# A change to a kernel

A Trainium2 kernel in Tile. Each change is traced through the code before it is run; then its result is given, and at the end why.

## The inputs

From the reference program:

~~~python
D_MODEL = 1024
BATCH = 1
SEQ = 1024
DEPTH = 1
CHUNK = 64
D_MIX = D_MODEL
D_MLSTM = D_MIX // 2
D_POOL = D_MIX - D_MLSTM
N_MLSTM_HEADS = 4
HEAD_DIM = D_MLSTM // N_MLSTM_HEADS
POOL_WINDOWS = (2, 4, 8, 16)
N_POOL_GROUPS = len(POOL_WINDOWS)
POOL_GROUP_DIM = D_POOL // N_POOL_GROUPS
CONV_WIDTH = 4
D_FF = 4 * D_MODEL
OFF_Q = 0
OFF_K = OFF_Q + D_MLSTM
OFF_V = OFF_K + D_MLSTM
OFF_G = OFF_V + D_MLSTM
OFF_O = OFF_G + 2 * N_MLSTM_HEADS
OFF_P = OFF_O + D_MLSTM
D_IN = OFF_P + D_POOL
ALPHA = (2.0 * DEPTH) ** 0.25
BETA = (8.0 * DEPTH) ** -0.25
LN_EPS = 1e-5
kernel_name = "hymba_mlstm_multiscale_pool_deepnorm"
_first_inputs = setup_inputs
_narrow_inputs = setup_inputs
~~~

The reference program's inputs, by name, type and shape:

~~~text
x: float32 [1, 1024, 1024]
w_in: float32 [1, 1024, 2568]
b_gate: float32 [1, 8]
w_conv: float32 [1, 4, 1024]
hn_g: float32 [1, 512]
w_pool: float32 [1, 4, 128, 128]
pool_scale: float32 [1, 512]
w_out: float32 [1, 1024, 1024]
ln1_g: float32 [1, 1024]
ln1_b: float32 [1, 1024]
w_ff1: float32 [1, 1024, 4096]
w_ff2: float32 [1, 4096, 1024]
ln2_g: float32 [1, 1024]
ln2_b: float32 [1, 1024]
~~~

## The kernel

This version passes the check below. Parts that the changes do not touch are left out, as marked.

~~~python
import math
from contextlib import ExitStack
import concourse.bass as bass
import concourse.tile as tile
from concourse import mybir
from concourse._compat import with_exitstack
from concourse.masks import make_identity
F32 = mybir.dt.float32
F32R = mybir.dt.float32r
I32 = mybir.dt.int32
AF = mybir.ActivationFunctionType
ALU = mybir.AluOpType
P = 128
ALPHA = 2.0 ** 0.25
EPS = 1e-5
NEG = -1.0e30
@with_exitstack
def trunk_layer(ctx: ExitStack, tc: tile.TileContext, x, w_in, b_gate, w_conv, hn_g,
                w_pool, pool_scale, w_out, ln1_g, ln1_b, w_ff1, w_ff2, ln2_g, ln2_b, out):
    nc = tc.nc
    pe, act, dve, pool, sp = nc.tensor, nc.scalar, nc.vector, nc.gpsimd, nc.sync
    x, out = x[0], out[0]
    w_in, b_gate, w_conv, hn_g = w_in[0], b_gate[0:1], w_conv[0], hn_g[0:1]
    w_pool, pool_scale, w_out = w_pool[0], pool_scale[0], w_out[0]
    w_ff1, w_ff2 = w_ff1[0], w_ff2[0]
    S, D = x.shape
    DFF = w_ff1.shape[1]
    KB = D // P
    NH = 4
    HT = 512
    TT = HT // P
    OQ, OK, OV, OO, OP = 0, 512, 1024, 1544, 2056
    const = ctx.enter_context(tc.tile_pool(name="const", bufs=1))
    wp = ctx.enter_context(tc.tile_pool(name="wp", bufs=14))
    rawp = ctx.enter_context(tc.tile_pool(name="rawp", bufs=6))
    zp = ctx.enter_context(tc.tile_pool(name="zp", bufs=8))
    small = ctx.enter_context(tc.tile_pool(name="small", bufs=2))
    ps_mm = ctx.enter_context(tc.tile_pool(name="ps_mm", bufs=4, space=bass.MemoryType.PSUM))
    ps_ml = ctx.enter_context(tc.tile_pool(name="ps_ml", bufs=2, space=bass.MemoryType.PSUM))
    ps_tr = ctx.enter_context(tc.tile_pool(name="ps_tr", bufs=2, space=bass.MemoryType.PSUM))
    dram = ctx.enter_context(tc.tile_pool(name="dram", bufs=2, space=bass.MemoryType.DRAM))
    early = ExitStack()
    bigp = early.enter_context(tc.tile_pool(name="bigp", bufs=42))
    cnt = [0]
    anchor, opened = [None], [None]
    def nm(s):
        cnt[0] += 1
        return f"{s}_{cnt[0]}"
    def big(shape, dt=F32, name="b"):
        return bigp.tile(shape, dt, tag="big", name=nm(name))
    def sml(shape, tag, bufs=2):
        return small.tile(shape, F32, tag=tag, name=nm(tag), bufs=bufs)
    def mmps(shape):
        return ps_mm.tile(shape, F32, tag="mm", name=nm("mm"))
    def mlps(shape):
        return ps_ml.tile(shape, F32, tag="ml", name=nm("ml"))
    def trps(shape):
        return ps_tr.tile(shape, F32, tag="tr", name=nm("tr"))
    def split(hi, lo, src):
        cast = act.copy(hi, src)
        dve.tensor_tensor(lo, src, hi.bitcast(F32), ALU.subtract)
        return cast
    def after(ins, anchor, wait=False):
        tc.add_manual_dep(
            ins.ins, anchor.ins.name,
            mybir.DependencyInfo(mybir.DependencyClass.Sync if wait else mybir.DependencyClass.NoSync, mybir.DependencyReason.DATA),
            reason="start of the load")
    def wpiece(src, n):
        raw = rawp.tile([P, 2, n], F32, tag="raw", name=nm("raw"))
        sp.dma_start(raw, src)
        hi = wp.tile([P, 2, n], F32R, tag="w", name=nm("whi"))
        lo = wp.tile([P, 2, n], F32R, tag="w", name=nm("wlo"))
        after(split(hi, lo, raw), opened[0])
        return hi, lo
    def wcols(w, c0, n):
        ps = []
        for i in range(KB // 2):
            src = w[2 * i * P:2 * (i + 1) * P, c0:c0 + n].rearrange("(two p) c -> p two c", p=P)
            ps.append(wpiece(src, n))
        return ps
    def mm3(ps, lh, ll, rh, rl, start, stop, grow=False):
        pe.matmul(ps, lhsT=lh, rhs=rh, start=start, stop=False, skip_group_check=grow)
        pe.matmul(ps, lhsT=lh, rhs=rl, start=False, stop=False, skip_group_check=grow)
        return pe.matmul(ps, lhsT=ll, rhs=rh, start=False, stop=stop, skip_group_check=grow)
    clock = [0]
    tasks = []
    def later(lag, fn):
        tasks.append((clock[0] + lag, len(tasks), fn))
    def tick(n=1):
        for _ in range(n):
            clock[0] += 1
            while True:
                due = [t for t in tasks if t is not None and t[0] <= clock[0]]
                if not due:
                    break
                t = min(due)
                tasks[t[1]] = None
                t[2]()
    ident = const.tile([P, P], F32, name="ident")
    make_identity(nc, ident)
    ones = const.tile([1, P], F32, name="ones")
    pool.memset(ones, 1.0)
    zcol = const.tile([16, 1], F32, name="zcol")
    pool.memset(zcol, 0.0)
    tri = const.tile([P, P], F32, name="tri")
    pool.memset(tri, 1.0)
    pool.affine_select(out=tri, in_=tri, pattern=[[1, P]], compare_op=ALU.is_ge, fill=0.0,
                       base=0, channel_multiplier=-1)
    mask = const.tile([P, P], F32, name="mask")
    pool.memset(mask, 0.0)
    pool.affine_select(out=mask, in_=mask, pattern=[[1, P]], compare_op=ALU.is_ge, fill=NEG,
                       base=0, channel_multiplier=-1)
    rcnt = const.tile([P, 16], F32, name="rcnt")
    for t in range(16):
        pool.memset(rcnt[:, t:t + 1], 1.0 / (t + 1))
    xraw = {}
    def load_x(jp, hc, parts=1):
        raw = rawp.tile([P, 2, 512], F32, tag="raw", name=nm("xraw"))
        n = 2 // parts
        for i in range(0, 2, n):
            sp.dma_start(raw[:, i:i + n, :], x[(2 * jp + i) * P:(2 * jp + i + n) * P, hc * 512:(hc + 1) * 512]
                         .rearrange("(two p) c -> p two c", p=P))
        xraw[jp, hc] = raw
    xT = {}
    def xT_alloc(hf):
        for kb in range(KB):
            if hf == 0:
                t = zp.tile([P, 2, HT], F32R, tag="z", name=nm("xT"))
            elif kb < 3:
                t = wp.tile([P, 2, HT], F32R, tag="w", name=nm("xT"))
            elif kb < 4:
                t = rawp.tile([P, 2, HT], F32R, tag="raw", name=nm("xT"))
            else:
                xT[hf, kb] = (big([P, HT], F32R, "xTh"), big([P, HT], F32R, "xTl"))
                continue
            xT[hf, kb] = (t[:, 0, :], t[:, 1, :])
    def x_turn(hf, j, kp, ps, b):
        raw = xraw[hf * 2 + j, kp // 2]
        for a in range(2):
            kc = (2 * kp + a) % 4
            pe.transpose(ps[:, a, b, :], raw[:, b, kc * P:(kc + 1) * P], ident)
    def x_split(hf, j, kp, ps):
        for a in range(2):
            hi, lo = xT[hf, 2 * kp + a]
            last = split(hi[:, 2 * j * P:(2 * j + 2) * P], lo[:, 2 * j * P:(2 * j + 2) * P],
                         ps[:, a].rearrange("p b t -> p (b t)"))
        return last
    def x_transpose(hf, j, hc):
        for kp in range(2 * hc, 2 * hc + 2):
            ps = trps([P, 2, 2, P])
            for b in range(2):
                x_turn(hf, j, kp, ps, b)
            last = x_split(hf, j, kp, ps)
        return last
    def first_block():
        raws, w = [], []
        load_x(0, 0, 2)
        for i in range(KB // 2):
            raw = rawp.tile([P, 2, 512], F32, tag="raw", name=nm("raw"))
# ... lines 160 to 169 left out
            w.append(tuple(wp.tile([P, 2, 512], F32R, tag="w", name=nm("w")) for _ in range(2)))
            if i == 1:
                load_x(0, 1)
        def w_split(kb):
            i, e = divmod(kb, 2)
            split(w[i][0][:, e], w[i][1][:, e], raws[i][:, e])
        pss = [mmps([P, 512]) for _ in range(2)]
        def rows(kb):
            wh, wl = w[kb // 2]
            for j, ps in enumerate(pss):
                s = slice(j * P, (j + 1) * P)
                anchor[0] = mm3(ps, xT[0, kb][0][:, s], xT[0, kb][1][:, s],
                                wh[:, kb % 2, :], wl[:, kb % 2, :], kb == 0, kb == KB - 1)
        idle = mmps([P, P])
        def spin(n):
            for _ in range(n):
                pe.matmul(idle, lhsT=ident, rhs=ident, start=True, stop=True)
        spin(6)
        turned = [trps([P, 2, 2, P]), mlps([P, 2, 2, P])]
        for b in range(2):
            for kp in range(2):
# ... lines 191 to 195 left out
        for kb in (1, 2, 3):
            w_split(kb)
        rows(0)
        rows(1)
        ps = [trps([P, 2, 2, P]) for _ in range(2)]
        for kp in range(2):
            for b in range(2):
# ... lines 203 to 207 left out
        rows(3)
        for kb in range(4, KB):
            if kb in (5, 6):
                w_split(kb)
# ... lines 212 to 214 left out
            if kb == 5:
                load_small()
            elif kb > 5:
                opened[0] = x_transpose(0, 1, kb - 6)
        return w, pss
    epsc = const.tile([P, 1], F32, name="epsc")
    pool.memset(epsc, EPS)
    bg = const.tile([P, 8], F32, name="bg")
    hng = big([P, 512], name="hng")
    prow = big([36, P], name="prow")
    pcol = const.tile([P, 36], F32, name="pcol")
    wpl = big([P, 4, P], name="wpl")
    wph, wpll = big([P, 4, P], F32R, "wph"), big([P, 4, P], F32R, "wpll")
    def load_small():
        for t, src in ((hng, hn_g.to_broadcast([P, 512])),
                       (prow[0:32, :], w_conv.rearrange("j (b p) -> (j b) p", p=P)),
                       (prow[32:36, :], pool_scale.rearrange("(b p) -> b p", p=P)),
                       (wpl, w_pool.rearrange("g c d -> c g d")),
                       (bg, b_gate.to_broadcast([P, 8]))):
            after(pool.dma_start(t, src), anchor[0], True)
    def small_parameters():
        ps = trps([P, 36])
        pe.transpose(ps, prow, ident[:36, :36])
        dve.tensor_copy(pcol, ps)
        split(wph, wpll, wpl)
    qkc = const.tile([P, 8, 3], F32, name="qkc")
    pc = const.tile([P, 4, 15], F32, name="pc")
    pool.memset(qkc, 0.0)
    pool.memset(pc, 0.0)
    mst = const.tile([1, 4], F32, name="mst")
    pool.memset(mst, 0.0)
    og, v1, qT, kT, gt, yTp, yTm = {}, {}, {}, {}, {}, {}, {}
    def o_evac(c, ps):
        if c < TT:
            og[c] = big([P, 512], name="og")
        else:
            if c % 2 == 0:
                og["pair"] = zp.tile([P, 2, 512], F32, tag="z", name=nm("og"))
            og[c] = og["pair"][:, c % 2, :]
        src = ps
        if c >= TT:
            act.copy(og[c], ps)
            src = og[c]
        def gate():
            after(act.activation(og[c], src, AF.Sigmoid), opened[0])
            pool.tensor_tensor(og[c], og[c], hng, ALU.mult)
        if c < TT:
            gate()
        else:
            later(6, gate)
    def proj_o(hf):
        if hf == 0:
            xT_alloc(0)
            with tc.manual_schedule(engines={mybir.EngineType.Activation, mybir.EngineType.DVE,
                                             mybir.EngineType.PE}):
                w, first = first_block()
        else:
            w, first = wcols(w_in, OO, 512), None
        for jp in range(TT // 2):
            js = (2 * jp, 2 * jp + 1)
            pss = first if hf == 0 and jp == 0 else [mmps([P, 512]) for _ in js]
            for kb in range(KB if pss is not first else 0):
                wh, wl = w[kb // 2]
                for j, ps in zip(js, pss):
                    s = slice(j * P, (j + 1) * P)
                    anchor[0] = mm3(ps, xT[hf, kb][0][:, s], xT[hf, kb][1][:, s],
                                    wh[:, kb % 2, :], wl[:, kb % 2, :], kb == 0, kb == KB - 1)
                if kb == 3:
                    tick()
            for j, ps in zip(js, pss):
                o_evac(hf * TT + j, ps)
            tick()
    def proj_vg(hf):
        w = wcols(w_in, OV, 520)
        gt[hf] = sml([P, TT, 8], "gt")
        for j in range(TT):
            c = hf * TT + j
            s = slice(j * P, (j + 1) * P)
# ... lines 293 to 306 left out
    def chan_mm(hf, w, cbs):
        pss = [mmps([P, HT]) for _ in cbs]
        for kb in range(KB):
            wh, wl = w[kb // 2]
            for cb, ps in zip(cbs, pss):
                s = slice(cb * P, (cb + 1) * P)
                anchor[0] = mm3(ps, wh[:, kb % 2, s], wl[:, kb % 2, s], xT[hf, kb][0], xT[hf, kb][1],
                                kb == 0, kb == KB - 1)
            if kb == 3:
                tick()
        return pss
    def proj_qk(hf, which, w=None):
        w = w or wcols(w_in, (OQ, OK)[which], 512)
        dst = (qT, kT)[which]
        for j in range(TT):
            c = hf * TT + j
            if hf == 0:
                dst[c] = big([P, 4, P], name="qk")
            else:
                if which == 1:
                    qT["pair", c] = zp.tile([P, 2, 4, P], F32, tag="z", name=nm("qk"))
                dst[c] = qT["pair", c][:, which]
        for cp in (0, 2):
            for cb, ps in zip((cp, cp + 1), chan_mm(hf, w, (cp, cp + 1))):
                b = 4 * which + cb
                u = big([P, HT + 3], name="u")
                dve.tensor_copy(u[:, 0:3], qkc[:, b, :])
                act.copy(u[:, 3:], ps)
                if hf == 0:
                    dve.tensor_copy(qkc[:, b, :], u[:, HT:HT + 3])
                a = big([P, HT], name="cv")
                dve.tensor_scalar(a, u[:, 0:HT], pcol[:, b:b + 1], None, op0=ALU.mult)
                for j in range(1, 4):
                    dve.scalar_tensor_tensor(a, u[:, j:j + HT], pcol[:, 8 * j + b:8 * j + b + 1], a,
                                             op0=ALU.mult, op1=ALU.add)
                for j in range(TT):
                    act.activation(dst[hf * TT + j][:, cb, :], a[:, j * P:(j + 1) * P], AF.Silu)
            tick()
        return w
# ... lines 346 to 373 left out
    def pool_map(hf, g, dh, dl):
        yp = mlps([P, HT])
        mm3(yp, wph[:, g, :], wpll[:, g, :], dh, dl, True, True)
        sc = pcol[:, 32 + g:33 + g]
        yh, yl = big([P, HT], F32R, "yph"), big([P, HT], F32R, "ypl")
        act.activation(yh, yp, AF.Copy, scale=sc)
        dve.scalar_tensor_tensor(yl, yp, sc, yh.bitcast(F32), op0=ALU.mult, op1=ALU.subtract)
        yTp[hf, g] = (yh, yl)
    def proj_p(hf):
        w = wcols(w_in, OP, 512)
        for gp in (0, 2):
            for g, ps in zip((gp, gp + 1), chan_mm(hf, w, (gp, gp + 1))):
                d = pool_mean(hf, g, ps)
                later(4, lambda g=g, d=d: pool_map(hf, g, *d))
            tick()
    G = {}
    def gates_stages(hf):
# ... lines 391 to 448 left out
        gs = big([16, 2, P], name="g_gs")
# ... lines 450 to 460 left out
        dr = dram.tile([2, 16, P], F32, tag="bounce", name=nm("bounce"))
        act.dma_start(dr.rearrange("a r t -> r a t"), gs)
        G[hf] = dict(so=so, ep=ep, b=ab, thr=thr, dr=dr)
    def gates(hf):
        st = gates_stages(hf)
        for lag in (0, 2, 3, 5, 6, 8):
            later(lag, lambda: next(st, None))
# ... lines 468 to 473 left out
        for _ in range(3):
# ... lines 475 to 481 left out
    C = big([P, 4, 129], name="C")
    def mlstm_stages(c):
        hf, j = divmod(c, TT)
# ... lines 485 to 497 left out
        ps = mlps([P, 4, P])
# ... lines 499 to 503 left out
        if not last:
# ... lines 505 to 509 left out
            vs = big([P, 4, 129], name="vs")
            pool.tensor_tensor(vs, v, g["ep"][:, 4 * j:4 * j + 4].unsqueeze(2).to_broadcast([P, 4, 129]),
                               ALU.mult)
        yield
        o = big([P, 4, 129], name="o")
        for hp in range(2):
            po = mlps([P, 2, 129])
            for i in range(2):
                h = 2 * hp + i
                if c:
                    pe.matmul(po[:, i, :], lhsT=si[:, h, :], rhs=C[:, h, :], start=True, stop=False)
                pe.matmul(po[:, i, :], lhsT=ng[:, h, :], rhs=v[:, h, :], start=(c == 0), stop=True)
            act.copy(o[:, 2 * hp:2 * hp + 2, :], po)
        if not last:
            for hp in range(2):
                pcl = mlps([P, 2, 129])
                for i in range(2):
                    h = 2 * hp + i
                    pe.matmul(pcl[:, i, :], lhsT=kt[:, h, :], rhs=vs[:, h, :], start=True, stop=True)
                if c == 0:
                    dve.tensor_copy(C[:, 2 * hp:2 * hp + 2, :], pcl)
                else:
                    for i in range(2):
                        h = 2 * hp + i
                        dve.scalar_tensor_tensor(C[:, h, :], C[:, h, :],
                                                 g["so"][:, 4 * j + h:4 * j + h + 1], pcl[:, i, :],
                                                 op0=ALU.mult, op1=ALU.add)
        r, st, mv, w = sml([P, 4], "n_r"), sml([P, 4, 6], "n_st"), sml([P, 4, 2], "n_mv"), sml([P, 4], "n_w")
        den = o[:, :, 128]
        dve.scalar_tensor_tensor(r, den, -1.0, den, op0=ALU.mult, op1=ALU.max)
        dve.tensor_tensor(r, r, g["thr"][:, 4 * j:4 * j + 4], ALU.max)
        dve.reciprocal(r, r)
        for h in range(4):
            dve.bn_stats(st[:, h, :], o[:, h, 0:128])
            dve.bn_aggr(mv[:, h, :], st[:, h, :])
        dve.tensor_tensor(w, mv[:, :, 1], r, ALU.mult)
        dve.tensor_tensor(w, w, r, ALU.mult)
        w = rsqrt_eps(w, 4)
        dve.tensor_tensor(w, w, r, ALU.mult)
        y = big([P, 4, P], name="y")
        for h in range(4):
            dve.tensor_scalar(y[:, h, :], o[:, h, 0:128], mv[:, h, 0:1], w[:, h:h + 1],
                              op0=ALU.subtract, op1=ALU.mult)
        dve.tensor_tensor(y.rearrange("p h d -> p (h d)"), y.rearrange("p h d -> p (h d)"), og[c], ALU.mult)
        yield
        pt = trps([P, 4, P])
        for h in range(4):
            pe.transpose(pt[:, h, :], y[:, h, :], ident)
        yh, yl = big([P, 4, P], F32R, "ymh"), big([P, 4, P], F32R, "yml")
        split(yh, yl, pt)
        yTm[c] = (yh, yl)
    def mlstm(hf):
        for i in range(TT):
            st = mlstm_stages(hf * TT + i)
            for lag in (max(2 * i - 2, 0), 2 * i + (i == 0), 2 * i + 2, min(2 * i + 5, 10)):
                later(lag, lambda st=st: next(st, None))
    def ln_stats(t, n, tag):
        return sml([P, n, 2, 6], f"{tag}_st{n}"), sml([P, n, 2], f"{tag}_mv{n}")
    def ln_rsqrt(v, n):
        s, w, t = (sml([P, n], f"l{n}_{i}") for i in "swt")
        act.activation(s, v, AF.Sqrt, bias=epsc)
        dve.tensor_scalar(w, v, EPS, -0.5, op0=ALU.add, op1=ALU.mult)
        dve.reciprocal(s, s)
        if n == 1:
            dve.scalar_tensor_tensor(t, s, s, w, op0=ALU.mult, op1=ALU.mult)
        else:
            dve.tensor_tensor(t, s, s, ALU.mult)
            dve.tensor_tensor(t, t, w, ALU.mult)
        dve.scalar_tensor_tensor(s, t, 1.5, s, op0=ALU.add, op1=ALU.mult)
        return s
    def ln_apply(zt, mv, i, r, gs, b):
        shift = sml([P, 1], "l_sh", 4)
        dve.scalar_tensor_tensor(shift, mv[:, i, 0:1], -1.0, r, op0=ALU.mult, op1=ALU.mult)
        act.activation(zt, zt, AF.Identity, scale=r, bias=shift)
        if len(gs) == 1:
            dve.tensor_tensor(zt, zt, gs[0], ALU.mult)
        else:
            for e in range(2):
                dve.tensor_tensor(zt[:, e, :], zt[:, e, :], gs[e], ALU.mult)
        pool.dma_start(zt.rearrange("p e c -> p (e c)"), b.to_broadcast([P, 1024]), accum_op=ALU.add)
    z = {}
    zt, ln1 = {}, {}
    def out_proj(e, gs):
        w = wcols(w_out, e * 512, 512)
        if e == 1:
            first_weights()
        for cp in range(0, S // P, 2):
            xr = rawp.tile([P, 2, 512], F32, tag="raw", name=nm("xres"))
            sp.dma_start(xr, x[cp * P:(cp + 2) * P, e * 512:(e + 1) * 512].rearrange("(two p) c -> p two c", p=P))
            pss = [mmps([P, 512]) for _ in range(2)]
            for n, kb in enumerate((4, 5, 6, 7, 0, 1, 2, 3)):
                wh, wl = w[kb // 2]
                for c, ps in zip((cp, cp + 1), pss):
                    hf, j = divmod(c, TT)
                    if kb >= 4:
                        lh, ll = (t[:, j * P:(j + 1) * P] for t in yTp[hf, kb - 4])
                    else:
                        lh, ll = (t[:, kb, :] for t in yTm[c])
                    mm3(ps, lh, ll, wh[:, kb % 2, :], wl[:, kb % 2, :], n == 0, n == KB - 1)
                if n == 3:
                    tick()
            if e == 0:
                ln1[cp] = (small.tile([P, 2, 2, 6], F32, tag="l1_st", name=nm("l1_st"), bufs=4),
                           sml([P, 2, 2], "l1_mv"))
            st, mv = ln1[cp]
            for i, ps in enumerate(pss):
                c = cp + i
                if e == 0:
                    zt[c] = zp.tile([P, 2, 512], F32, tag="z", name=nm("z"))
                    for d in range(2):
                        z[c, d] = zt[c][:, d, :]
                dve.scalar_tensor_tensor(z[c, e], xr[:, i, :], ALPHA, ps, op0=ALU.mult, op1=ALU.add)
                dve.bn_stats(st[:, i, e, :], z[c, e])
            if e == 1:
                for i in range(2):
                    dve.bn_aggr(mv[:, i, :], st[:, i])
                late = cp % TT == 2
                if late:
                    for i, d in ((0, 0), (0, 1), (1, 0), (1, 1)):
                        zs = z[cp + i, d]
                        dve.scalar_tensor_tensor(zs, zs, mv[:, i, 0:1], gs[d], op0=ALU.subtract, op1=ALU.mult)
                r = ln_rsqrt(mv[:, :, 1], 2)
                for i in range(2):
                    if late:
                        for d in range(2):
                            zs = z[cp + i, d]
                            dve.scalar_tensor_tensor(zs, zs, r[:, i:i + 1], gs[2 + d], op0=ALU.mult, op1=ALU.add)
                    else:
                        ln_apply(zt[cp + i], mv, i, r[:, i:i + 1], gs[:2], ln1_b)
            if e == 1 and cp % TT == 2:
                x1_later(cp // TT)
            tick()
    xq = {}
    def x1_transpose(hf, kbs, alloc):
        for kb in kbs:
            if kb % 2 == 0:
                xq[kb // 4, hf, kb % 4 // 2] = alloc()
            t = xq[kb // 4, hf, kb % 4 // 2]
            ps = trps([P, TT, P])
            for j in range(TT):
                pe.transpose(ps[:, j, :], z[hf * TT + j, kb // 4][:, (kb % 4) * P:(kb % 4 + 1) * P], ident)
            act.copy(t[:, kb % 2, :], ps.rearrange("p j t -> p (j t)"))
    def x_second(j):
        for hc in range(2):
            load_x(2 + j, hc)
        if j == 0:
            xT_alloc(1)
        later(1, lambda: x_transpose(1, j, 0))
        later(1, lambda: x_transpose(1, j, 1))
    def rawt(name):
        return rawp.tile([P, 2, 512], F32, tag="raw", name=nm(name))
    def x1_later(hf):
        if hf == 0:
            for i, lag in enumerate((3, 3, 4, 4)):
                later(lag, lambda i=i: x1_transpose(0, (2 * i, 2 * i + 1), lambda: rawt("x1")))
            later(4, first_tokens)
            later(5, lambda: first_weights(2))
    def quad(name="q"):
        return fq.tile([P, 2, 512], F32, tag="q", name=nm(name))
    def opnd(t, last=False):
        pl, tag = (fq, "q") if last else (wp, "w")
        hi = pl.tile([P, 2, 512], F32R, tag=tag, name=nm("oh"))
        lo = pl.tile([P, 2, 512], F32R, tag=tag, name=nm("ol"))
        split(hi, lo, t)
        return hi, lo
    NR = DFF // 1024
    C2 = range(2)
    flip = [0]
    def aux():
        flip[0] ^= 1
        return (mlps, trps)[flip[0]]([P, 512])
    banks = [lambda: mmps([P, 512]), aux]
    def product(L, R, ps, first, outer="k", ms=range(4)):
        steps = [(p, kk) for p in C2 for kk in C2]
        its = [(s, m) for s in steps for m in ms] if outer == "k" else \
            [(s, m) for m in ms for s in steps]
        for (p, kk), m in its:
            s = slice(m * P, (m + 1) * P)
            anchor[0] = mm3(ps[m], L[p][0][:, kk, s], L[p][1][:, kk, s], R[p][0][:, kk, :], R[p][1][:, kk, :],
                            first and p == 0 and kk == 0, p == 1 and kk == 1, not first)
    WQ1 = {1: ((0, 0),), 7: ((0, 0), (1, 0)), 5: ((1, 0), (1, 1)), 6: ((1, 0), (1, 1), (0, 0)),
           3: ((1, 0), (1, 1), (0, 0), (0, 1)), 2: ((0, 1),), 4: ((1, 1),)}
    WQ2 = {1: ((0, 0),), 5: ((0, 0), (0, 1)), 6: ((0, 0), (0, 1), (1, 1)),
           4: ((0, 0), (0, 1), (1, 1), (1, 0)), 3: ((1, 1),), 7: ((1, 1), (0, 1)), 2: ((1, 0),)}
    def w_source(r, ph, q, p):
        if ph == 0:
            f, k = q
            return w_ff1[k * 512 + p * 256:k * 512 + (p + 1) * 256,
                         r * 1024 + f * 512:r * 1024 + (f + 1) * 512].rearrange("(two p) c -> p two c", p=P)
        f, d = q
        r0 = r * 1024 + f * 512 + p * 256
        return w_ff2[r0:r0 + 256, d * 512:(d + 1) * 512].rearrange("(two p) c -> p two c", p=P)
    grown = {}
    def weights(r, ph, i):
        parts = (WQ1, WQ2)[ph][i]
        for p in C2:
            t, have = grown.pop((r, ph, parts[:-1], p), (None, 0)) if len(parts) > 1 else (None, 0)
            if t is None:
                t = quad("w")
                sp.dma_start(t, w_source(r, ph, parts[0], p))
                have = 1
            for q in parts[have:]:
                pool.dma_start(t, w_source(r, ph, q, p), accum_op=ALU.add)
            grown[r, ph, parts, p] = (t, len(parts))
    def operands(r, ph, i, last=False):
        return [opnd(grown[r, ph, (WQ1, WQ2)[ph][i], p][0], last) for p in C2]
    ORDER = ((1, 5, 6, 3, 7, 2, 4), (1, 2, 5, 6, 3, 7, 4))
    CHAIN = {1: 0, 6: 0, 7: 0, 4: 0, 2: 1, 5: 1, 3: 1}
    FIRST = (1, 2, 5)
    jobs = [(r, ph, i) for r in range(NR) for ph in C2
            for i in ORDER[(r, ph) in ((0, 0), (NR - 1, 1))]]
    xs = {}
    xt = {}
    XSRC = {1: (0, 0), 2: (1, 0), 6: (0, 0), 5: "t1", 7: (0, 1), 3: (1, 1), 4: (1, 0)}
    def x_sums(i, p):
        b11, b12, b21, b22 = (xq.get((k, t, p)) for k in C2 for t in C2)
        if i == 5:
            xt[p] = rawt("xt")
            dve.tensor_tensor(xt[p], b11, b12, ALU.subtract)
        elif i == 6:
            dve.scalar_tensor_tensor(b11, xt[p], -1.0, b22, op0=ALU.mult, op1=ALU.subtract)
        elif i == 7:
            dve.tensor_tensor(b12, b22, b12, ALU.subtract)
        elif i == 4:
            dve.scalar_tensor_tensor(b21, b11, -1.0, b21, op0=ALU.mult, op1=ALU.subtract)
    def x_right(r, i):
        res = []
        for p in C2:
            if r == 0:
                x_sums(i, p)
                t = xt[p] if i == 5 else xq[(*XSRC[i], p)]
                res.append(opnd(t))
                d = dram.tile([P, 2, 512], F32, tag=f"xs{i}{p}", name=nm("xs"), bufs=1)
                pool.dma_start(d, t)
                xs[i, p] = d
            else:
                t = rawt("xs")
                after(sp.dma_start(t, xs[i, p]), anchor[0])
                res.append(opnd(t))
        return res
    H = {}
    def h_left(i, last):
        res = []
        for p in C2:
            if i == 5:
                H["s", p] = quad("hs")
                dve.tensor_tensor(H["s", p], H[1, 0, p], H[1, 1, p], ALU.subtract)
                dve.tensor_tensor(H[1, 0, p], H[0, 0, p], H[1, 0, p], ALU.subtract)
            elif i == 6:
                dve.tensor_tensor(H[0, 0, p], H["s", p], H[0, 0, p], ALU.subtract)
            elif i == 3:
                dve.tensor_tensor(H["s", p], H[0, 0, p], H[0, 1, p], ALU.add)
            key = {1: (0, 0), 5: "s", 6: (0, 0), 3: "s", 7: (1, 0), 2: (0, 1), 4: (1, 1)}[i]
            res.append(opnd(H["s", p] if key == "s" else H[(*key, p)], last))
        return res
    firsts = {}
    def first_weights(i=1):
        firsts[i] = []
        for p in C2:
            t = rawt("w")
            sp.dma_start(t, w_source(0, 0, WQ1[i][0], p))
            firsts[i].append(opnd(t))
    def first_tokens():
        firsts["x"] = x_right(0, 1)
    def prep(n):
        r, ph, i = jobs[n]
        if n == 0:
            L, R = firsts[1], firsts["x"]
        elif n == 1:
            L, R = firsts[2], x_right(r, i)
        elif ph == 0:
            L, R = operands(r, ph, i), x_right(r, i)
        else:
            last = n == len(jobs) - 1
            L, R = h_left(i, last), operands(r, ph, i, last)
        k = n + 1 + (n == 0)
        if n != 1 and k < len(jobs):
            weights(*jobs[k])
        return L, R
    def evict1(i, ps):
        for m in range(4):
            p, mm = divmod(m, 2)
            if i in (1, 6, 5):
                key = {1: (0, 0), 6: (1, 0), 5: (1, 1)}[i]
                if mm == 0:
                    H[(*key, p)] = quad("h")
                act.copy(H[(*key, p)][:, mm, :], ps[m])
            elif i in (2, 7, 3):
                t = H[(*{2: (0, 0), 7: (1, 1), 3: (1, 0)}[i], p)]
                dve.tensor_tensor(t[:, mm, :], t[:, mm, :], ps[m], ALU.add)
                if mm:
                    dve.scalar_tensor_tensor(t, t, 0.0, t, op0=ALU.min if i == 7 else ALU.max, op1=ALU.mult)
            else:
                if mm == 0:
                    H[0, 1, p] = quad("h")
                t = H[0, 1, p]
                act.activation(t[:, mm, :], ps[m], AF.Relu, scale=-1.0)
                if mm:
                    dve.tensor_tensor(t, t, t, ALU.mult)
    def evict2(i, ps, r, js=range(4)):
        t, d, sign = {1: (0, 0, 1), 2: (0, 0, 1), 6: (0, 1, -1), 3: (0, 1, 1), 5: (1, 1, 1), 7: (1, 1, -1),
                      4: (1, 0, 1)}[i]
        op = ALU.add if sign == 1 else ALU.subtract
        final = r == NR - 1 and i in (2, 3, 7, 4)
        for j in js:
            c = t * 4 + j
            zs = z[c, d]
            if final:
                if c not in ln2:
                    ln2[c] = sml([P, 8], "l2_sum", 8)
                dve.scalar_tensor_tensor(zs, ps[j], float(sign), zs, op0=ALU.mult, op1=ALU.add,
                                         accum_out=ln2[c][:, d:d + 1])
                if i in (3, 4):
                    finish(c)
            elif r == 0 and i in (1, 6, 5, 4):
                dve.scalar_tensor_tensor(zs, zs, ALPHA, ps[j], op0=ALU.mult, op1=op)
            else:
                dve.tensor_tensor(zs, zs, ps[j], op)
    ln2, gb2 = {}, []
    def finish(c):
        q = ln2[c]
        neg, ss, s, w, u, shift = (q[:, k:k + 1] for k in range(2, 8))
        zf, (g, b) = zt[c], gb2
        dve.tensor_scalar(neg, q[:, 0:1], q[:, 1:2], -1.0 / 1024, op0=ALU.add, op1=ALU.mult)
        act.activation(quad("sq"), zf, AF.Square, bias=neg, accum_out=ss)
        if c >= 5:
            dve.scalar_tensor_tensor(zf, zf, neg, g, op0=ALU.add, op1=ALU.mult)
        act.activation(s, ss, AF.Sqrt, bias=epsc, scale=1.0 / 1024)
        dve.tensor_scalar(w, ss, -0.5 / 1024, -0.5 * EPS, op0=ALU.mult, op1=ALU.add)
        dve.reciprocal(s, s)
        dve.scalar_tensor_tensor(u, s, s, w, op0=ALU.mult, op1=ALU.mult)
        dve.scalar_tensor_tensor(s, u, 1.5, s, op0=ALU.add, op1=ALU.mult)
        if c < 5:
            dve.tensor_tensor(shift, neg, s, ALU.mult)
            act.activation(zf, zf, AF.Identity, scale=s, bias=shift)
            dve.tensor_tensor(zf, zf, g, ALU.mult)
            pool.dma_start(zf, b, accum_op=ALU.add)
            sp.dma_start(out[c * P:(c + 1) * P, :], zf.rearrange("p e c -> p (e c)"))
            return
        for e in C2:
            dve.scalar_tensor_tensor(z[c, e], z[c, e], s, b[:, e, :], op0=ALU.mult, op1=ALU.add)
            (act if c == 7 and e == 0 else pool if c == 5 else sp).dma_start(out[c * P:(c + 1) * P, e * 512:(e + 1) * 512], z[c, e])
    proj_o(0)
    small_parameters()
    proj_p(0)
    proj_vg(0)
    gates(0)
    later(1, lambda: x_second(0))
    later(3, lambda: x_second(1))
    proj_qk(0, 0)
    w_k = proj_qk(0, 1)
    proj_qk(1, 1, w_k)
    later(1, lambda: mlstm(0))
    proj_vg(1)
    gates(1)
    proj_o(1)
    proj_qk(1, 0)
    later(1, lambda: mlstm(1))
    proj_p(1)
    gs1 = [big([P, 512], name="lngb") for _ in range(4)]
    for e in range(4):
        src = (ln1_g, ln1_b)[e // 2][0:1, e % 2 * 512:(e % 2 + 1) * 512]
        after(pool.dma_start(gs1[e], src.to_broadcast([P, 512])), anchor[0])
    out_proj(0, gs1)
    out_proj(1, gs1)
    early.close()
    fq = ctx.enter_context(tc.tile_pool(name="fq", bufs=21, reuse_waits="tile"))
    ready = prep(0)
    open_ps = {}
    for n, (r, ph, i) in enumerate(jobs):
        L, R = ready
        if n == 1:
            x1_transpose(1, range(KB), lambda: quad("x1"))
        if n + 1 < len(jobs):
            ready = prep(n + 1)
        which = CHAIN[i]
        if i in FIRST:
            open_ps[which] = [banks[which ^ ph]() for _ in range(4)]
        ps = open_ps[which]
        if (r, ph, i) == (NR - 1, 1, 5):
            for v in (ln2_g, ln2_b):
                t = quad("lngb")
                after(pool.dma_start(t.rearrange("p e c -> p (e c)"), v.to_broadcast([P, 1024])), anchor[0])
                gb2.append(t)
        fin = r == NR - 1 and ph == 1 and i in (2, 3, 7, 4)
        if n == len(jobs) - 2:
            fs = {i: (L, R), jobs[-1][2]: ready}
            for k, m in ((7, 0), (7, 1), (4, 0), (7, 2), (4, 1), (7, 3), (4, 2), (4, 3)):
                product(*fs[k], ps, False, "m", (m,))
                evict2(k, ps, r, (m,))
            break
        product(L, R, ps, i in FIRST, "m" if fin else "k")
        if ph == 0:
            evict1(i, ps)
        else:
            evict2(i, ps, r)
_INS = ["x", "w_in", "b_gate", "w_conv", "hn_g", "w_pool", "pool_scale", "w_out",
        "ln1_g", "ln1_b", "w_ff1", "w_ff2", "ln2_g", "ln2_b"]
def kernel(**inputs):
    import numpy as _np
    import concourse.bacc as _bacc
    from concourse.bass_utils import run_bass_kernel_spmd as _run
    nc = _bacc.Bacc("TRN2", target_bir_lowering=False, num_devices=1)
    arrays, args = {}, []
    for name in _INS:
        a = _np.ascontiguousarray(inputs[name])
        arrays[f"in_{name}_dram"] = a
        args.append(nc.dram_tensor(f"in_{name}_dram", a.shape, mybir.dt.from_np(a.dtype),
                                   kind="ExternalInput").ap())
    shape = tuple(inputs["x"].shape)
    args.append(nc.dram_tensor("out_0_dram", shape, F32, kind="ExternalOutput").ap())
# ... lines 921 to 925 left out
~~~

## The check

Each version is built for the chip and then run in the instruction-level simulator with its race detector on. The run must end, and the outputs must be finite and agree with the reference within bounds. A version can fail by a data race, a semaphore race, a deadlock, NaN or inf, wrong values, a read of memory that it has not written, or a refusal by the build. The simulator fills memory that was never written with NaN and refuses most reads of bytes that still belong to an earlier tile. Tile gives a tile its slot at its first write; tiles of one tag take their slots in the order in which the code first writes them, while other ready work may be reordered; a deadlock over slots is found when the kernel is built. The race detector takes semaphore waits and drains, with what follows from them, as order. Queue order serves between TensorE's matmuls and transposes, except in the row-tile case below; on another engine it does not order a compute instruction's write after an earlier compute instruction's read, whatever the distance. It also counts as data races, when nothing orders them, two engines on one PSUM bank and 32-partition quadrant, reads included; two matmuls from different row tiles of one tiling mode into one bank and quadrant; and two Pool instructions in which different Q7 cores both read or both write the same 16 partitions, the cores being counted from each operand's start partition. A wait on an engine's compute instruction covers its earlier compute instructions. Most reads of SBUF or PSUM bytes last written under another tensor's name are refused, padding included.

## Change 1, to the kernel above

~~~diff
--- before.py
+++ after.py
@@ -65,11 +65,12 @@
             ins.ins, anchor.ins.name,
             mybir.DependencyInfo(mybir.DependencyClass.Sync if wait else mybir.DependencyClass.NoSync, mybir.DependencyReason.DATA),
             reason="start of the load")
-    def wpiece(src, n):
+    def wpiece(src, n, pool_of=wp):
         raw = rawp.tile([P, 2, n], F32, tag="raw", name=nm("raw"))
         sp.dma_start(raw, src)
-        hi = wp.tile([P, 2, n], F32R, tag="w", name=nm("whi"))
-        lo = wp.tile([P, 2, n], F32R, tag="w", name=nm("wlo"))
+        tag = "w" if pool_of is wp else "raw"
+        hi = pool_of.tile([P, 2, n], F32R, tag=tag, name=nm("whi"))
+        lo = pool_of.tile([P, 2, n], F32R, tag=tag, name=nm("wlo"))
         after(split(hi, lo, raw), opened[0])
         return hi, lo
     def wcols(w, c0, n):
@@ -221,20 +222,22 @@
     pool.memset(epsc, EPS)
     bg = const.tile([P, 8], F32, name="bg")
     hng = big([P, 512], name="hng")
-    prow = big([36, P], name="prow")
-    pcol = const.tile([P, 36], F32, name="pcol")
+    prow = big([52, P], name="prow")
+    pcol = const.tile([P, 52], F32, name="pcol")
     wpl = big([P, 4, P], name="wpl")
     wph, wpll = big([P, 4, P], F32R, "wph"), big([P, 4, P], F32R, "wpll")
     def load_small():
         for t, src in ((hng, hn_g.to_broadcast([P, 512])),
                        (prow[0:32, :], w_conv.rearrange("j (b p) -> (j b) p", p=P)),
                        (prow[32:36, :], pool_scale.rearrange("(b p) -> b p", p=P)),
+                       (prow[36:44, :], ln1_g.rearrange("o (b p) -> (o b) p", p=P)),
+                       (prow[44:52, :], ln1_b.rearrange("o (b p) -> (o b) p", p=P)),
                        (wpl, w_pool.rearrange("g c d -> c g d")),
                        (bg, b_gate.to_broadcast([P, 8]))):
             after(pool.dma_start(t, src), anchor[0], True)
     def small_parameters():
-        ps = trps([P, 36])
-        pe.transpose(ps, prow, ident[:36, :36])
+        ps = trps([P, 52])
+        pe.transpose(ps, prow, ident[:52, :52])
         dve.tensor_copy(pcol, ps)
         split(wph, wpll, wpl)
     qkc = const.tile([P, 8, 3], F32, name="qkc")
@@ -561,7 +564,7 @@
     def mlstm(hf):
         for i in range(TT):
             st = mlstm_stages(hf * TT + i)
-            for lag in (max(2 * i - 2, 0), 2 * i + (i == 0), 2 * i + 2, min(2 * i + 5, 10)):
+            for lag in (max(2 * i - 2, 0), 2 * i + (i == 0), 2 * i + 2, 2 * i + 6 if hf else min(2 * i + 5, 10)):
                 later(lag, lambda st=st: next(st, None))
     def ln_stats(t, n, tag):
         return sml([P, n, 2, 6], f"{tag}_st{n}"), sml([P, n, 2], f"{tag}_mv{n}")
@@ -577,30 +580,24 @@
             dve.tensor_tensor(t, t, w, ALU.mult)
         dve.scalar_tensor_tensor(s, t, 1.5, s, op0=ALU.add, op1=ALU.mult)
         return s
-    def ln_apply(zt, mv, i, r, gs, b):
-        shift = sml([P, 1], "l_sh", 4)
-        dve.scalar_tensor_tensor(shift, mv[:, i, 0:1], -1.0, r, op0=ALU.mult, op1=ALU.mult)
-        act.activation(zt, zt, AF.Identity, scale=r, bias=shift)
-        if len(gs) == 1:
-            dve.tensor_tensor(zt, zt, gs[0], ALU.mult)
-        else:
-            for e in range(2):
-                dve.tensor_tensor(zt[:, e, :], zt[:, e, :], gs[e], ALU.mult)
-        pool.dma_start(zt.rearrange("p e c -> p (e c)"), b.to_broadcast([P, 1024]), accum_op=ALU.add)
     z = {}
     zt, ln1 = {}, {}
-    def out_proj(e, gs):
-        w = wcols(w_out, e * 512, 512)
-        if e == 1:
-            first_weights()
-        for cp in range(0, S // P, 2):
+    wo = {}
+    def out_weights(e):
+        wo[e] = []
+        for i in range(KB // 2):
+            src = w_out[2 * i * P:2 * (i + 1) * P, e * 512:(e + 1) * 512].rearrange("(two p) c -> p two c", p=P)
+            wo[e].append(wpiece(src, 512, pool_of=rawp if (e, i) == (0, 1) else wp))
+    def out_proj(hf, e):
+        w = wo[e]
+        for cp in (hf * TT, hf * TT + 2):
             xr = rawp.tile([P, 2, 512], F32, tag="raw", name=nm("xres"))
             sp.dma_start(xr, x[cp * P:(cp + 2) * P, e * 512:(e + 1) * 512].rearrange("(two p) c -> p two c", p=P))
             pss = [mmps([P, 512]) for _ in range(2)]
             for n, kb in enumerate((4, 5, 6, 7, 0, 1, 2, 3)):
                 wh, wl = w[kb // 2]
                 for c, ps in zip((cp, cp + 1), pss):
-                    hf, j = divmod(c, TT)
+                    j = c % TT
                     if kb >= 4:
                         lh, ll = (t[:, j * P:(j + 1) * P] for t in yTp[hf, kb - 4])
                     else:
@@ -623,32 +620,33 @@
             if e == 1:
                 for i in range(2):
                     dve.bn_aggr(mv[:, i, :], st[:, i])
-                late = cp % TT == 2
-                if late:
-                    for i, d in ((0, 0), (0, 1), (1, 0), (1, 1)):
-                        zs = z[cp + i, d]
-                        dve.scalar_tensor_tensor(zs, zs, mv[:, i, 0:1], gs[d], op0=ALU.subtract, op1=ALU.mult)
                 r = ln_rsqrt(mv[:, :, 1], 2)
                 for i in range(2):
-                    if late:
-                        for d in range(2):
-                            zs = z[cp + i, d]
-                            dve.scalar_tensor_tensor(zs, zs, r[:, i:i + 1], gs[2 + d], op0=ALU.mult, op1=ALU.add)
+                    zs = zt[cp + i]
+                    if cp % TT == 2 and i == 1:
+                        dve.tensor_scalar(zs, zs, mv[:, i, 0:1], r[:, i:i + 1],
+                                          op0=ALU.subtract, op1=ALU.mult)
                     else:
-                        ln_apply(zt[cp + i], mv, i, r[:, i:i + 1], gs[:2], ln1_b)
+                        shift = sml([P, 1], "l_sh", 4)
+                        dve.scalar_tensor_tensor(shift, mv[:, i, 0:1], -1.0, r[:, i:i + 1],
+                                                 op0=ALU.mult, op1=ALU.mult)
+                        act.activation(zs, zs, AF.Identity, scale=r[:, i:i + 1], bias=shift)
             if e == 1 and cp % TT == 2:
                 x1_later(cp // TT)
             tick()
     xq = {}
-    def x1_transpose(hf, kbs, alloc):
+    def x1_transpose(hf, kbs, alloc, start=None):
         for kb in kbs:
             if kb % 2 == 0:
                 xq[kb // 4, hf, kb % 4 // 2] = alloc()
             t = xq[kb // 4, hf, kb % 4 // 2]
             ps = trps([P, TT, P])
             for j in range(TT):
-                pe.transpose(ps[:, j, :], z[hf * TT + j, kb // 4][:, (kb % 4) * P:(kb % 4 + 1) * P], ident)
-            act.copy(t[:, kb % 2, :], ps.rearrange("p j t -> p (j t)"))
+                t0 = pe.transpose(ps[:, j, :], z[hf * TT + j, kb // 4][:, (kb % 4) * P:(kb % 4 + 1) * P], ident)
+                if start is not None:
+                    after(t0, start)
+            act.activation(t[:, kb % 2, :], ps.rearrange("p j t -> p (j t)"), AF.Identity,
+                           scale=pcol[:, 36 + kb:37 + kb], bias=pcol[:, 44 + kb:45 + kb])
     def x_second(j):
         for hc in range(2):
             load_x(2 + j, hc)
@@ -660,10 +658,10 @@
         return rawp.tile([P, 2, 512], F32, tag="raw", name=nm(name))
     def x1_later(hf):
         if hf == 0:
-            for i, lag in enumerate((3, 3, 4, 4)):
+            for i, lag in enumerate((7, 7, 8, 8)):
                 later(lag, lambda i=i: x1_transpose(0, (2 * i, 2 * i + 1), lambda: rawt("x1")))
-            later(4, first_tokens)
-            later(5, lambda: first_weights(2))
+            later(8, first_tokens)
+            later(9, lambda: first_weights(2))
     def quad(name="q"):
         return fq.tile([P, 2, 512], F32, tag="q", name=nm(name))
     def opnd(t, last=False):
@@ -679,8 +677,8 @@
         flip[0] ^= 1
         return (mlps, trps)[flip[0]]([P, 512])
     banks = [lambda: mmps([P, 512]), aux]
-    def product(L, R, ps, first, outer="k", ms=range(4)):
-        steps = [(p, kk) for p in C2 for kk in C2]
+    STEPS = [(p, kk) for p in C2 for kk in C2]
+    def product(L, R, ps, first, outer="k", ms=range(4), steps=STEPS):
         its = [(s, m) for s in steps for m in ms] if outer == "k" else \
             [(s, m) for m in ms for s in steps]
         for (p, kk), m in its:
@@ -700,13 +698,15 @@
         r0 = r * 1024 + f * 512 + p * 256
         return w_ff2[r0:r0 + 256, d * 512:(d + 1) * 512].rearrange("(two p) c -> p two c", p=P)
     grown = {}
-    def weights(r, ph, i):
+    def weights(r, ph, i, hold):
         parts = (WQ1, WQ2)[ph][i]
         for p in C2:
             t, have = grown.pop((r, ph, parts[:-1], p), (None, 0)) if len(parts) > 1 else (None, 0)
             if t is None:
                 t = quad("w")
-                sp.dma_start(t, w_source(r, ph, parts[0], p))
+                load = sp.dma_start(t, w_source(r, ph, parts[0], p))
+                if hold is not None:
+                    after(load, hold, True)
                 have = 1
             for q in parts[have:]:
                 pool.dma_start(t, w_source(r, ph, q, p), accum_op=ALU.add)
@@ -747,6 +747,16 @@
                 after(sp.dma_start(t, xs[i, p]), anchor[0])
                 res.append(opnd(t))
         return res
+    gb1 = []
+    def residual(k):
+        if not gb1:
+            t = quad("lngb")
+            after(pool.dma_start(t.rearrange("p e c -> p (e c)"), ln1_g.to_broadcast([P, 1024])), anchor[0])
+            gb1.append(t)
+            return
+        for c in (2 * k - 2, 2 * k - 1):
+            dve.tensor_tensor(zt[c], zt[c], gb1[0], ALU.mult)
+            pool.dma_start(zt[c].rearrange("p e c -> p (e c)"), ln1_b.to_broadcast([P, 1024]), accum_op=ALU.add)
     H = {}
     def h_left(i, last):
         res = []
@@ -784,7 +794,7 @@
             L, R = h_left(i, last), operands(r, ph, i, last)
         k = n + 1 + (n == 0)
         if n != 1 and k < len(jobs):
-            weights(*jobs[k])
+            weights(*jobs[k], ends[n - 3] if 3 <= n <= 6 else None)
         return L, R
     def evict1(i, ps):
         for m in range(4):
@@ -866,21 +876,20 @@
     proj_qk(1, 0)
     later(1, lambda: mlstm(1))
     proj_p(1)
-    gs1 = [big([P, 512], name="lngb") for _ in range(4)]
-    for e in range(4):
-        src = (ln1_g, ln1_b)[e // 2][0:1, e % 2 * 512:(e % 2 + 1) * 512]
-        after(pool.dma_start(gs1[e], src.to_broadcast([P, 512])), anchor[0])
-    out_proj(0, gs1)
-    out_proj(1, gs1)
+    out_weights(0)
+    out_proj(0, 0)
+    out_weights(1)
+    out_proj(0, 1)
+    out_proj(1, 0)
+    first_weights()
+    out_proj(1, 1)
     early.close()
     fq = ctx.enter_context(tc.tile_pool(name="fq", bufs=21, reuse_waits="tile"))
+    open_ps, ends = {}, []
     ready = prep(0)
-    open_ps = {}
     for n, (r, ph, i) in enumerate(jobs):
         L, R = ready
-        if n == 1:
-            x1_transpose(1, range(KB), lambda: quad("x1"))
-        if n + 1 < len(jobs):
+        if n + 1 < len(jobs) and n != 1:
             ready = prep(n + 1)
         which = CHAIN[i]
         if i in FIRST:
@@ -898,9 +907,19 @@
                 product(*fs[k], ps, False, "m", (m,))
                 evict2(k, ps, r, (m,))
             break
-        product(L, R, ps, i in FIRST, "m" if fin else "k")
+        if n == 1:
+            product(L, R, ps, True, "k", (1, 3), STEPS[:3])
+            x1_transpose(1, range(KB), lambda: quad("x1"), anchor[0])
+            ready = prep(2)
+            product(L, R, ps, True, "k", (1, 3), STEPS[3:])
+            product(L, R, ps, True, "k", (0, 2))
+        else:
+            product(L, R, ps, i in FIRST, "m" if fin else "k")
+        ends.append(anchor[0])
         if ph == 0:
             evict1(i, ps)
+            if 2 <= n <= 6:
+                residual(n - 2)
         else:
             evict2(i, ps, r)
 _INS = ["x", "w_in", "b_gate", "w_conv", "hn_g", "w_pool", "pool_scale", "w_out",
~~~

### Trace

1. The hunks in order.
 - `wpiece` gains `pool_of`; hi/lo may land in `rawp` tag "raw" (6 slots) instead of `wp` tag "w" (14).
 - `prow` grows to [52, P], `pcol` to [P, 52]; two Pool DMAs load `ln1_g`, `ln1_b` into rows 36..51; the transpose uses `ident[:52, :52]`.
 - `mlstm`: the last lag for hf 1 becomes 2i+6.
 - `ln_apply` is removed; `out_weights(e)` is split from `out_proj(hf, e)`; piece (0, 1) goes to `rawp`.
 - LN1 leaves z normalised only; `x1_transpose` applies gain and bias from `pcol`, with an optional edge `start`.
 - `x1_later` lags become 7, 7, 8, 8, 8, 9.
 - `product` gains `steps`; `weights` gains `hold`; `residual` is new with one "q" tile, `gb1`.
 - The driver drops `gs1`, reorders the projections, keeps `ends`, and splits job 1's product.

2. New parameter columns. `ln1_g` is [1, 1024], since the old code slices `[0:1, ...512]`. "o (b p) -> (o b) p" gives 8 rows, 36..43; the bias takes 44..51. The transpose writes all 128 partitions by 52 columns, and `dve.tensor_copy(pcol, ps)` copies all of them. Block kb of `x1_transpose` reads features kb*128.. of z (`kb // 4`, `kb % 4`), so `pcol[:, 36+kb]` and `pcol[:, 44+kb]` are the matching columns, kb=7 giving 43 and 51. Every byte has a writer before its first read. 52 input partitions start at 0; the output row is 208 bytes, within one bank. The Trainium skill's ScalarE page computes func(scale*in+bias) with per-partition [128,1] scale and bias, and PSUM is a legal ScalarE input.

3. Clock. Let B be the tick at which `mlstm(1)` runs; it is the first tick of `proj_p(1)`, which ticks B..B+3. Each `cp` in `out_proj` ticks twice: (0,0) B+4..B+7, (0,1) B+8..B+11, (1,0) B+12..B+15, (1,1) B+16..B+19. Last mLSTM stages fall at B+6, 8, 10, 12. Does `out_proj(1, 0)` ask for a missing `yTm`? For cp=4 it reads `yTm[4]`, `yTm[5]` after n=3, set by B+8; for cp=6 `yTm[7]`, set at B+12, is read after B+14. `pool_map` for hf 1 runs at B+4 and B+6. All keys exist.

4. `x1_later(0)` is called at clock B+10, before the closing tick. Lags 7, 8, 9 give B+17, B+18, B+19: after cp=4 of (1,1), mid cp=6, and its last tick. Would a task be lost? The last tick of the last `out_proj` is exactly B+19, so `first_weights(2)` still fires before `early.close()`, and `firsts["x"]`, `firsts[2]` exist for `prep(0)` and `prep(1)`.

5. `zp`, 8 slots. In the second half four q/k pairs and two `og` pairs take 6, leaving 2 for `zt[0]`, `zt[1]`. `zt[2]`, `zt[3]` are first written between B+6 and B+7. The stage that ends with `vs` for chunk 4 runs by B+1 and for chunk 5 by B+2; where q and k are read is partly left out, but the printed later stages read `si`, `kt`, `ng`, `v`, not the pairs. Stage C reads `og` for 4 and 5 at B+2, B+4, so that pair frees as well. `zt[4..7]` come after B+12, when every hf 1 chunk has passed stage C (B+8). No zt slot depends on later work.

6. `wp`, 14 slots. `wo[0]` holds 6 here and `wo[1]` 8: exactly 14. `proj_p`'s 8 pieces and the three `xT` tiles precede and drain. `first_weights()` needs 4 and stands after `out_proj(1, 0)`, the last reader of `wo[0]`, so 6 are free. Suspicion: at B+18 `first_tokens` wants 4 more, 8+4+4 = 16? By that mid tick, n=0..3 of cp=6 has made the last reads of `wo[1][2]` and `wo[1][3]`, 4 tiles. Held are 4+4, plus 4 gives 12. At B+19 `firsts[2]` makes 12 again with `wo[1]` gone.

7. `rawp`, 6 slots. `wo[0][1]` holds 2 until `out_proj(1, 0)` ends; raw loads and `xres` rotate in the other 4. In `out_weights(0)` the hf 1 `xT` tile may hold one until `proj_p(1)` ends, leaving room for raw, hi, lo. From B+17 two `xq` tiles, then four at B+18, plus `xr` of cp=6: 5. The two loads of `first_weights(2)` use the sixth, then what `xr` or the first split releases. Later `xt` takes two beside four `xq`: 6. No cycle.

8. Job 1's split product. Job 1 is i=2, chain 1, ph 0, so `banks[1]` is `aux`; `flip` starts at 0, so the four are tr, ml, tr, ml. The pair (1, 3) is the two ml banks. The eight transposes rotate in the two tr banks, and `ps[0]`, `ps[2]` are first written only by the later `(0, 2)` product, so by first-write order they come after the transposes. Would calling `tile()` early block? Slots go at first write, so no.

9. Accumulation. `start` is `first and p == 0 and kk == 0`, true once per ps[m]; `STEPS[3:]` holds only (1, 1), so start is false and stop true. The `(0, 2)` call covers all four steps. Each m has its own bank; the transposes between them write other banks. The Trainium skill's PSUM page says first_mm clears its bank and quadrants only, so ml sums survive. Products of m are complete before `evict1(2, ps)`.

10. `prep(2)` now stands within job 1. Its `x_sums(5)` reads `xq[0, 1, p]`, made by `x1_transpose(1, ...)` just above. It wants 8 wp tiles while job 1 holds 8, so 6 fit and the last 2 wait for `L[0]`/`R[0]`, released by the `(0, 2)` product. That product waits for tr banks, hence for the x1 copies on ACT, which do not wait on those last splits. No circle.

11. `ends`. `prep(3)` runs in trip n=2 with `ends` of length 2 and indexes 0; `prep(6)` in trip 5 with length 5 indexes 3. In `prep(0)` and `prep(2)` the conditional gives None. `prep(4)`..`prep(6)` start new loads, held by Sync on matmuls of earlier jobs (`ends[1]`..`ends[3]`), which cannot depend on those weights. `prep(3)` grows an existing tile, so its hold is unused.

12. `residual`. Trip n=2 loads `gb1`; n=3..6 cover c=0..7 in pairs. All transposes of z precede, and `evict2`, which scales z by ALPHA, starts at n=7. So x1 = normalised*g+b both in the transposed operand and in z. Accesses are tracked per tile, so the DVE multiply, the accumulate DMA and the later read are ordered; the accumulate sits on Pool, as the DMA page asks.
 "q" slots: after n=2 about 11, n=4 about 17 (chain weights 2, x1 4, H 6, two new weight pairs 4, `gb1` 1). Adding jobs[7]'s pair and H[0, 1] before counting any release gives 21, the limit, and earlier weights and x1 tiles have gone by then.

13. `bigp`. The four `gs1` tiles are gone, while a later last stage keeps a y tile longer by one or two ticks. `l1_mv` with two slots is first written at `bn_aggr`, two cps apart from its reads, so rotation holds. `l_sh` has 4. The hidden parts of `mlstm_stages` are not needed beyond step 5.

14. `after(t0, start)` adds NoSync edges from the hf 1 transposes to an earlier matmul on the same engine, acyclic. It needs `pe.transpose` to return its instruction, which no printed line shows; `mm3` relies on the same for `pe.matmul`.

15. Weighing. No fault is found. The riskiest access is the tr bank use in job 1, closed by the `(1, 3)` then `(0, 2)` order with slots given at first write; next is `wp` at exactly 14, closed by `first_weights()` standing after `out_proj(1, 0)`. The leftover doubt is a slot cycle in the builder. The forecast is a pass.

Verdict before the run: it passes the check (chance of passing: 82 in 100).

### Result

The version passed the check.

## Why change 1 passed

A near version deadlocked:

~~~text
DeadlockException: Deadlock detected!
Tile whi_577_3208 (needed by I-3210, InstTensorCopy from kernel.py::60) is waiting for a slot of tag 'w' of pool 'wp' (bufs=14); all of that tag's slots are held by whi_494_2847, whi_497_2853, whi_500_2859, whi_503_2865, whi_568_3190, whi_571_3196, whi_574_3202, wlo_495_2848, wlo_498_2854, wlo_501_2860, wlo_504_2866, wlo_569_3191, wlo_572_3197, wlo_575_3203.
Tile w_631_3562 (needed by I-3563, InstDMACopy from kernel.py::779) is waiting for a slot of tag 'raw' of pool 'rawp' (bufs=6); all of that tag's slots are held by raw_576_3206, w_628_3556, xres_579_3212, xres_601_3347, xres_611_3427, xres_621_3496.
[cut]
~~~

From that version to this one:

~~~diff
--- before.py
+++ after.py
@@ -69,6 +69,7 @@
         raw = rawp.tile([P, 2, n], F32, tag="raw", name=nm("raw"))
         sp.dma_start(raw, src)
-        hi = wp.tile([P, 2, n], F32R, tag="w", name=nm("whi"))
-        lo = wp.tile([P, 2, n], F32R, tag="w", name=nm("wlo"))
+        tag = "w" if pool_of is wp else "raw"
+        hi = pool_of.tile([P, 2, n], F32R, tag=tag, name=nm("whi"))
+        lo = pool_of.tile([P, 2, n], F32R, tag=tag, name=nm("wlo"))
         after(split(hi, lo, raw), opened[0])
         return hi, lo
~~~

The tightest place is tag "w" of `wp`, `bufs=14`. `out_weights(1)` is called while `wo[0]` must live on: `out_proj(1, 0)` still reads it. Each `wo[e]` is four pieces of hi and lo, 8 tiles, so both in `wp` would need 16. The line `tag = "w" if pool_of is wp else "raw"` with `pool_of.tile` puts piece (0, 1) into `rawp`, so `wp` holds 6 + 8 = 14.

The near version still wrote `wp.tile(...)` for both. Its message lists the 14 holders as eight tiles of one set (`whi_494` to `wlo_504`, likely `wo[0]`) and six of the next (`whi_568` to `wlo_575`, likely three pieces of `wo[1]`), with `whi_577` waiting, the fourth piece.

`out_proj(0, 1)` needs that piece in its first four steps, since kb 6 and 7 read `w[3]`. `out_proj(1, 0)`, whose reads free `wo[0]`, takes its "mm" tiles later; tiles of a tag are first written in code order, and the unfinished products of `out_proj(0, 1)` hold all four "mm" slots. That closes the cycle. The full "raw" tag looks like a consequence: `raw_576` awaits its split and the `xres` tiles await their products.

The rule, slots plus first-write order, comes from the check's text; the counts come from the code and the message.

On a chip. No chip run of this version is shown, and a pass in the simulator leaves that open.

The trace in hindsight. The forecast was right. Step 6 decided it: "`wo[0]` holds 6 here and `wo[1]` 8: exactly 14", and step 7 counts the 2 moved into `rawp`.
False words: step 6, "`proj_p`'s 8 pieces": `KB // 2` gives 4 pieces, 8 tiles. Step 8, "The eight transposes": eight tr tiles, 8 × TT = 32 transposes. Step 13, `l1_mv` "two cps apart from its reads": `bn_aggr` and the reads by `ln_rsqrt` and the normalisation stand in the same cp; it is the slot's next tile that comes at least two cps later.
Step 15 credits the 14 to `first_weights()` placement, but the near run shows that the `rawp` placement is what makes 14 hold.
The pass settles the slot-cycle doubts of steps 7, 10 and 12 and the returned instruction of step 14. Step 5 leans on left-out lines of `mlstm_stages` for the q/k reads.

To carry over. When a reordering keeps two weight sets alive at once, count both sets' hi and lo tiles against the tag's `bufs`, and check that the argument meant to move a piece to another pool really reaches its `tile()` calls.
